# A change to a kernel

A Trainium2 kernel in Tile. Each change is traced through the code before it is run; then its result is given, and at the end why.

## The inputs

From the reference program:

~~~python
D_MODEL = 1024
BATCH = 1
SEQ = 256
DEPTH = 2
DEC_BATCH = 8
DEC_SEQ = 4
PAST_LEN = 2048
PAGE_SIZE = 128
HEAD_DIM = 128
DN_HEADS = 4
DN_DK = HEAD_DIM
DN_DV = HEAD_DIM
DN_QKV = 2 * DN_HEADS * DN_DK + DN_HEADS * DN_DV
CONV_W = 4
RET_HEADS = 4
RET_DK = HEAD_DIM
RET_DV = HEAD_DIM
RET_WIDTH = RET_HEADS * RET_DV
ROPE_BASE = 10000.0
ML_HEADS = 4
ML_DK = HEAD_DIM
ML_DV = HEAD_DIM
ML_WIDTH = ML_HEADS * ML_DV
D_FF = 4 * D_MODEL
CHUNK = 64
DEEPNORM_ALPHA = (2 * DEPTH) ** 0.25
DEEPNORM_BETA = (8 * DEPTH) ** -0.25
LN_EPS = 1e-5
RMS_EPS = 1e-6
PROJ_SIZES = (DN_QKV, DN_HEADS * DN_DV, DN_HEADS, DN_HEADS,
              RET_HEADS * RET_DK, RET_HEADS * RET_DK, RET_WIDTH, RET_WIDTH,
              ML_HEADS * ML_DK, ML_HEADS * ML_DK, ML_WIDTH, ML_WIDTH, ML_HEADS, ML_HEADS,
              3 * D_MODEL)
PROJ_WIDTH = sum(PROJ_SIZES)
kernel_name = 'hybrid_deltanet_retention_mlstm_step'
~~~

The reference program's inputs, by name, type and shape:

~~~text
x_prompt: float32 [1, 256, 1024]
x_sample: float32 [8, 4, 1024]
state_dn_conv: float32 [2, 8, 3, 1536]
state_dn_S: float32 [2, 8, 4, 128, 128]
state_ret_R: float32 [2, 8, 4, 128, 128]
state_ml_C: float32 [2, 8, 4, 128, 128]
state_ml_n: float32 [2, 8, 4, 128]
state_ml_m: float32 [2, 8, 4]
w_in: float32 [2, 1024, 9232]
dn_conv_w: float32 [2, 4, 1536]
dn_A_log: float32 [2, 4]
dn_dt_bias: float32 [2, 4]
dn_norm_w: float32 [2, 128]
ml_i_bias: float32 [2, 4]
ml_f_bias: float32 [2, 4]
ml_norm_w: float32 [2, 512]
w_br_a: float32 [2, 512, 1024]
w_br_b: float32 [2, 512, 1024]
w_br_c: float32 [2, 512, 1024]
w_out: float32 [2, 1024, 1024]
ln1_g: float32 [2, 1024]
ln1_b: float32 [2, 1024]
w_ff1: float32 [2, 1024, 4096]
w_ff2: float32 [2, 4096, 1024]
ln2_g: float32 [2, 1024]
ln2_b: float32 [2, 1024]
~~~

## The kernel

This version passes the check below. Parts that the changes do not touch are left out, as marked.

~~~python
from contextlib import nullcontext
import numpy as np
import concourse.bass as bass
import concourse.tile as tile
from concourse import mybir
from concourse._compat import with_exitstack
F32 = mybir.dt.float32
F32R = mybir.dt.float32r
BF16 = mybir.dt.bfloat16
I32 = mybir.dt.int32
AF = mybir.ActivationFunctionType
ALU = mybir.AluOpType
AX = mybir.AxisListType
PSUM = bass.MemoryType.PSUM
DRAM = bass.MemoryType.DRAM
AHEAD_IN = (0, 0, 0, 0, 1, 2, 3, 4, 5)
AHEAD_FF = (0, 0, 0, 0, 0, 0, 0, 0, 5)
GROUP = 3
FILL_C = (3, 3, 2, 3)
FILL_T = (12, 8, 8)
FILL_M = (4, 4, 4)
FILL_Q = (72, 8, 8, 2)
FILL_X = (8, 11, 10, 9, 8, 8, 10, 10, 9)
P = 128
D = 1024
T = 288
TP = 256
NB = 8
NS = 4
H = 4
L = 2
DFF = 4096
ALPHA = (2 * L) ** 0.25
LN_EPS = 1e-5
RMS_EPS = 1e-6
PAST = 2048
BIG = 1e30
SEG = {}
# ... lines 39 to 44 left out
CVW = 315
SB0 = 259
CONST = {}
_W = 0
# ... lines 49 to 54 left out
CONST_W = _W
def host_consts():
    c = np.zeros((P, CONST_W), np.float32)
    def put(n, a):
        o, s = CONST[n]
        c[:, o:o + s] = a
# ... lines 61 to 63 left out
    pos = np.concatenate([np.arange(TP), np.tile(PAST + np.arange(NS), NB)]).astype(np.float32)
# ... lines 65 to 81 left out
    same = (hh[:, None] == hh[None, :]) & (bb[:, None] == bb[None, :])
# ... lines 83 to 116 left out
    stk = np.zeros((P, 10))
    for i, (hi, lo) in enumerate((((0, 2), (1,)), ((0, 1), (2,)))):
        stk[:, 2 * i + 1] = np.isin(part, lo)
        stk[:, 2 * i] = np.isin(part, hi) - 1.0 * np.isin(part, lo)
    stk[:, 4], stk[:, 5] = b2 == 0, b2 == 1
    for h in range(H):
# ... lines 123 to 137 left out
    eye16 = np.tile(np.eye(16, dtype=np.float32).reshape(1, 256), (72, 1))
    return c, m.reshape(P, -1), sel, lgam, np.eye(P, dtype=np.float32), eye16
CHUNKS = ("dq", "dk", "dv", "z", "rq", "rk", "rv", "rg", "mq", "mk", "mv", "mo", "g")
# ... lines 141 to 145 left out
VECS = {}
_V = 0
# ... lines 148 to 151 left out
VEC_W = _V
def tiles_of(w, kt, cw):
    l, k, n = w.shape
    w = w.reshape(l, k // (kt * P), kt, P, n // cw, cw)
    return np.ascontiguousarray(w.transpose(0, 1, 4, 3, 2, 5)).reshape(l, k // (kt * P), n // cw, P, kt * cw)
# ... lines 157 to 180 left out
    def put(n, a):
        o, s = VECS[n]
        v[:, :, o:o + s] = a
# ... lines 184 to 197 left out
    c, m, sel, _, eye, eye16 = host_consts()
    d.update({"c_f32": c, "c_msk": m, "c_sel": sel, "c_id": eye, "c_eye": eye16})
    return d
OUTS = (("y", (P, 8 * T)), ("o_conv", (L, P, 12 * 27)), ("p_S", (L, P, 512)), ("p_R", (L, P, 512)),
# ... lines 202 to 209 left out
    ps = [asc(r[k].reshape(L, P, H, P).transpose(0, 2, 1, 3)).reshape(L, 1, H, P, P) for k in ("p_S", "p_R", "p_C")]
# ... lines 211 to 218 left out
def tile_trunk(ctx, tc, a):
    nc = tc.nc
    GAM4 = host_consts()[3]
    V, S, G, PE, SP = nc.vector, nc.scalar, nc.gpsimd, nc.tensor, nc.sync
    def pool(name, bufs, **k):
        return ctx.enter_context(tc.tile_pool(name=name, bufs=bufs, **k))
    cp = pool("cp", 1)
    wp = pool("wp", 4)
    xp = pool("xp", 1)
# ... lines 228 to 235 left out
    def nm(s):
        cnt[0] += 1
        return f"{s}_{cnt[0]}"
    def B(name, dt=F32):
        return bp.tile([P, 1260], dt, tag="B", name=nm(name))
    def u9(tl):
        return tl[:, :1152].rearrange("p (u s) -> p u s", s=P)
    def h4(tl):
        return tl[:, :1152].rearrange("p (h t) -> p h t", t=T)
    def HT(name, dt=F32):
        return hp.tile([P, 512], dt, tag="H", name=nm(name))
    def R(name, dt=F32):
        return rp.tile([P, T], dt, tag="R", name=nm(name))
    def PX(name):
        return pmx.tile([P, 512], F32, tag="px", name=nm(name))
    def PM(name):
        return pmm.tile([P, 512], F32, tag="pm", name=nm(name))
    def K(name, *shape, dt=F32, bufs=None):
        kw = {} if bufs is None else {"bufs": bufs}
        return kp.tile([P] + list(shape), dt, tag=name, name=nm(name), **kw)
    XF = xp.tile([P, 8, T], F32, tag="XF", name=nm("XF"))
    XH = xp.tile([P, 8, T + 2], F32R, tag="XH", name=nm("XH"))
    XL = xp.tile([P, 8, T + 2], F32R, tag="XL", name=nm("XL"))
    ones = cp.tile([P, P], F32, name="ones")
    V.memset(ones, 1.0 / 128.0)
    QM = [cp.tile([P, H, T], F32, name=f"QM{i}") for i in range(2)]
    for m_ in QM:
        G.memset(m_, 0.0)
    RB = cp.tile([P, T], F32R, name="RB")
    V.memset(RB.bitcast(F32), 0.0)
    vec = cp.tile([P, L, VEC_W], F32, name="vec")
    ident = cp.tile([P, P], F32, name="ident")
    cst = cp.tile([P, CONST_W], F32, name="cst")
    msk = cp.tile([P, 7, P], BF16, name="msk")
    selr = cp.tile([P, 8], F32, name="selr")
    sel = cp.tile([P, 8], F32R, name="sel")
    def C(n):
        o, s_ = CONST[n]
        return cst[:, o:o + s_]
    def VEC(l, n_, i, n=1):
        o = VECS[n_][0] + i
        return vec[:, l, o:o + n]
    def split(dst_h, dst_l, src, scale=None):
        if scale is None:
            S.copy(dst_h, src)
            V.tensor_tensor(dst_l, src, dst_h.bitcast(F32), op=ALU.subtract)
        else:
            S.activation(dst_h, src, AF.Copy, scale=scale)
            V.scalar_tensor_tensor(dst_l, src, scale, dst_h.bitcast(F32), op0=ALU.mult, op1=ALU.subtract)
    class Stream:
        def __init__(self, blocks, KT):
            self.blocks, self.KT, self.after = list(blocks), KT, None
            self.ready = []
        def get(self, where="W", parts=1):
            if not self.ready:
                KT = self.KT
                sw = 1024 // KT
                r = wp.tile([P, KT, sw], F32, tag="wr", name=nm("wr"))
                blk = self.blocks.pop(0).rearrange("p (k c) -> p k c", k=KT)
                ks = [slice(i * KT // parts, (i + 1) * KT // parts) for i in range(parts)]
                for k in ks:
                    SP.dma_start(r[:, k, :], blk[:, k, :])
                if where == "W":
                    hi = wp.tile([P, KT, sw], F32R, tag="wh", name=nm("wh"), bufs=3)
                    lo = wp.tile([P, KT, sw], F32R, tag="wl", name=nm("wl"), bufs=3)
                else:
                    hi, lo = (B(n_, F32R)[:, :1024].rearrange("p (k c) -> p k c", k=KT) for n_ in ("bh", "bl"))
                for k in ks:
                    S.copy(hi[:, k, :], r[:, k, :])
                    with nullcontext() if self.after is None else tc.issue_after(self.after):
                        V.tensor_tensor(lo[:, k, :], r[:, k, :], hi[:, k, :].bitcast(F32), op=ALU.subtract)
                self.ready = [(hi[:, :, q:q + P], lo[:, :, q:q + P]) for q in range(0, sw, P)]
            return self.ready.pop(0)
    def mm3(ps, hi, lo, xh, xl, start=True, stop=True):
        KT = len(xh)
        for k in range(KT):
            PE.matmul(ps, hi[:, k, :], xh[k], start=start and k == 0, stop=False)
            PE.matmul(ps, hi[:, k, :], xl[k], start=False, stop=False)
            PE.matmul(ps, lo[:, k, :], xh[k], start=False, stop=stop and k == KT - 1)
    def mm3_group(pss, tiles, xh, xl, ks=range(8)):
        for k in ks:
            for ps, (hi, lo) in zip(pss, tiles):
                PE.matmul(ps, hi[:, k, :], xh[k], start=k == 0, stop=False)
                PE.matmul(ps, hi[:, k, :], xl[k], start=False, stop=False)
                PE.matmul(ps, lo[:, k, :], xh[k], start=False, stop=k == 7)
    def rsqrt(out, x, shape):
        f = (lambda n_: K(f"{n_}{shape[0]}", *shape))
        y, t_ = f("rsy"), f("rst")
        V.tensor_scalar(y.bitcast(I32), x.bitcast(I32), 1, None, op0=ALU.logical_shift_right)
        V.tensor_scalar(y.bitcast(I32), y.bitcast(I32), -1, 0x5F1FFFF9, op0=ALU.mult, op1=ALU.add)
        V.tensor_tensor(t_, y, y, op=ALU.mult)
        V.tensor_tensor(t_, t_, x, op=ALU.mult)
        V.tensor_scalar(t_, t_, -0.703952253, 0.703952253 * 2.38924456, op0=ALU.mult, op1=ALU.add)
        V.tensor_tensor(y, y, t_, op=ALU.mult)
        V.tensor_tensor(t_, y, y, op=ALU.mult)
        V.tensor_tensor(t_, t_, x, op=ALU.mult)
        u_ = f("rsu")
        V.tensor_scalar(u_, t_, 0.375, -1.25, op0=ALU.mult, op1=ALU.add)
        V.tensor_tensor(u_, u_, t_, op=ALU.mult)
        V.scalar_tensor_tensor(out, u_, 1.875, y, op0=ALU.add, op1=ALU.mult)
    def bc(col, n):
        return col.unsqueeze(2).to_broadcast([col.shape[0], col.shape[1], n])
    def bcm(m, n):
        return m.unsqueeze(1).to_broadcast([P, n, m.shape[1]])
    GRP = ((0, 4), (4, 8), (8, 9))
    def transpose9(src_p, src_s, evac):
        for g, (u0, u1) in enumerate(GRP):
            ps = PX("tp")
            for u in range(u0, u1):
                src = src_p(u // 4, u % 4) if u < 8 else src_s
                PE.transpose(ps[:, (u - u0) * P:(u - u0 + 1) * P], src, ident)
            evac(u0, u1, ps[:, :(u1 - u0) * P].rearrange("p (u s) -> p u s", s=P))
    ps = PX("warm")
    for _ in range(14):
        PE.matmul(ps[:, :T], RB[:, :P], RB, start=True, stop=True)
    first_st, dv_st = (Stream([a["w_in"][0, CH0[n_] + i] for i in range(4)], 8) for n_ in ("dk", "dv"))
    for q in range(4):
        SP.dma_start(XF[:, 2 * q:2 * q + 2, :],
                     a["xT"].rearrange("p (f t) -> p f t", t=T)[:, 2 * q:2 * q + 2, :])
        split(XH[:, 2 * q:2 * q + 2, :T], XL[:, 2 * q:2 * q + 2, :T], XF[:, 2 * q:2 * q + 2, :])
        if q == 0:
            tiles0 = [first_st.get("B", 2)]
    def in_stream(l, seg, n):
        return Stream([a["w_in"][l, CH0[seg] + i] for i in range(n)], 8)
    def gate_weights(l):
        gw = R("gw")[:, :TP].rearrange("p (k c) -> p k c", k=8)
        SP.dma_start(gw.rearrange("p k c -> p (k c)"), a["w_gate"][l])
        return gw
    def prefetch_in(l):
        sk, sv = in_stream(l, "dk", 4), in_stream(l, "dv", 4)
        got, gw = [], []
        def at(f):
            if f == 2:
                gw.append(gate_weights(l))
            n = AHEAD_IN[f]
            while len(got) < n:
                got.append((sk if len(got) < 4 else sv).get("B"))
            return got[:GROUP], (got[GROUP:], sv, gw[0] if gw else None)
        return at
    tiles0 += [first_st.get("B", 2), first_st.get("B", 2)]
    first = [], None
    SP.dma_start(vec.rearrange("p l v -> p (l v)"), a["vec"])
    for hi, lo in tiles0:
        ps = PM("pj")
        mm3(ps[:, :T], hi, lo, [XH[:, k, :T] for k in range(8)], [XL[:, k, :T] for k in range(8)])
        first[0].append(ps[:, :T])
    first = first[0], ([first_st.get("B"), dv_st.get("B")], dv_st, gate_weights(0))
    for l in range(L):
        xh = [XH[:, k, :T] for k in range(8)]
        xl = [XL[:, k, :T] for k in range(8)]
        later = []
        def tick(n=1):
            while later and n:
                later.pop(0)()
                n -= 1
        def proj(seg, fn, st=None, done=(), n=4):
            st = in_stream(l, seg, n) if st is None else st
            for j in range(n):
                if j < len(done):
                    fn(j, done[j])
                    continue
                hi, lo = st.get()
                ps = PM("pj")
                mm3(ps[:, :T], hi, lo, xh, xl)
                fn(j, ps[:, :T])
                tick()
        class Filler:
            def __init__(self, seg, ev):
                self.st, self.ev, self.j, self.k = in_stream(l, seg, 4), ev, 0, 0
                self.done = self.then = None
            def __call__(self, n, ms=None):
                ms = 3 * n if ms is None else ms
                if self.j == 4 and self.then:
                    return self.then(0, ms)
                ins = None
                while ms and self.j < 4:
                    if self.k == 0:
                        self.w, self.ps = self.st.get(), PM("pj")
                    k, i = divmod(self.k, 3)
                    ins = PE.matmul(self.ps[:, :T], self.w[i // 2][:, k, :], (xh, xl, xh)[i][k], start=self.k == 0,
                                    stop=self.k == 23)
                    self.k, ms = self.k + 1, ms - 1
                    if self.k == 24:
                        self.ev(self.j, self.ps[:, :T])
                        self.j, self.k = self.j + 1, 0
                        tick()
                        if self.j == 4:
                            if self.done:
                                self.done()
                            if self.then:
                                ins = self.then(0, ms) or ins
                            return ins
                return ins
        def paced(fill, ms, f):
            if not ms:
                return f()
            with tc.issue_after(pe_last[0].ins):
                ins = fill(0, ms)
            with tc.issue_after(ins.ins) if ins is not None else nullcontext():
                return f()
        pe_last = [None]
        tiles, st_dv, gw = first[1]
        tiles = tiles + [st_dv.get()]
        if l == 0:
            c0 = CONST["cos"][0]
            SP.dma_start(cst[:, :c0], a["c_f32"][:, :c0])
            SP.dma_start(ident, a["c_id"])
            SP.dma_start(selr, a["c_sel"])
            G.dma_start(msk, a["c_msk"].rearrange("p (m s) -> p m s", s=P))
            V.tensor_copy(sel, selr)
        pss = [PX("pj2") for _ in tiles]
        mm3_group([p_[:, :T] for p_ in pss], tiles, xh, xl)
        pss = [p_[:, :T] for p_ in pss]
        def silu_gate(seg, fill=False):
            ZG = h4(B("ZG"))
            def ev(j, ps):
                S.activation(ZG[:, j, :], ps, AF.Tanh, scale=0.5)
                V.scalar_tensor_tensor(ZG[:, j, :], ZG[:, j, :], 1.0, ps, op0=ALU.add, op1=ALU.mult)
            if fill:
                return ZG, Filler(seg, ev)
            proj(seg, ev)
            return ZG
        def tproj(seg, scale=None, fill=False):
            X_ = h4(B(seg))
            def ev(j, ps):
                if scale is None:
                    S.copy(X_[:, j, :], ps)
                else:
                    S.activation(X_[:, j, :], ps, AF.Copy, scale=scale)
            if fill:
                return X_, Filler(seg, ev)
            proj(seg, ev)
            return X_
        def sample_of(X_, name):
            s_ = K(name, H, 32, bufs=1)
            V.tensor_copy(s_, X_[:, :, TP:T])
            return s_.rearrange("p h t -> p (h t)")
        def rotary(X_):
            Y_ = h4(B("rot"))
            SP.dma_start(Y_[0:64], X_[64:128])
            SP.dma_start(Y_[64:128], X_[0:64])
            V.tensor_tensor(X_, X_, bcm(C("cos"), 4), op=ALU.mult)
            V.tensor_tensor(Y_, Y_, bcm(C("sin"), 4), op=ALU.mult)
            V.tensor_tensor(X_, X_, Y_, op=ALU.add)
            return X_
# ... lines 481 to 483 left out
        def conv_group(gi, seg, st=None, done=()):
            CV = B("CV")
# ... lines 486 to 490 left out
            def ev(j, ps):
                S.copy(cv[:, j, 3:SB0], ps[:, :TP])
                S.copy(cvs[:, j, :, 3:7], ps[:, TP:T].rearrange("p (b t) -> p b t", t=NS))
# ... lines 494 to 498 left out
            CO = B("CO")
# ... lines 500 to 513 left out
        GT = R("GT")
        ps = PX("gate")
# ... lines 516 to 520 left out
        ps = PX("gate")
# ... lines 522 to 536 left out
        G.memset(RS2, 0.0)
        S.activation(RS1[0:4], GT[0:4], AF.Tanh, scale=0.5)
        V.tensor_scalar(RS1[0:4], RS1[0:4], 0.5, 0.5, op0=ALU.mult, op1=ALU.add)
        U = R("U")
        V.tensor_scalar(U, GT, C("sgn"), None, op0=ALU.mult)
        E_ = R("E")
        S.activation(E_, U, AF.Abs)
        S.activation(E_, E_, AF.Exp, scale=-1.0)
        den = R("den")
        V.tensor_scalar(den, E_, 2.0, None, op0=ALU.add)
        V.reciprocal(den, den)
        V.tensor_tensor(E_, E_, den, op=ALU.mult)
        s2 = den
        V.tensor_tensor(s2, E_, E_, op=ALU.mult)
        pl = R("pl")
        V.tensor_scalar(pl, s2, 1.0 / 13, None, op0=ALU.mult)
        for d_ in (11, 9, 7, 5, 3):
            V.scalar_tensor_tensor(pl, pl, 1.0 / d_, s2, op0=ALU.add, op1=ALU.mult)
        V.scalar_tensor_tensor(pl, pl, 1.0, E_, op0=ALU.add, op1=ALU.mult)
        V.tensor_scalar(U, U, 0.0, None, op0=ALU.max)
        V.scalar_tensor_tensor(U, pl, 2.0, U, op0=ALU.mult, op1=ALU.add)
        V.tensor_scalar(U, U, sc, None, op0=ALU.mult)
        CS = R("CS")
        V.tensor_tensor_scan(CS, C("rm"), U, 0.0, op0=ALU.mult, op1=ALU.add)
        Fr, gc = CS[32:36], CS[64:68]
        IT = R("IT")
        V.tensor_copy(IT[32:36], GT[96:100])
        ar = RS1[32:36]
        V.tensor_tensor(ar, IT[32:36], Fr, op=ALU.subtract)
        ax_ = IT[32:36]
        V.tensor_copy(ax_, ar)
        V.tensor_scalar(ax_[:, 0:1], ax_[:, 0:1], 0.0, None, op0=ALU.max)
        V.tensor_tensor(ax_[:, TP::NS], ax_[:, TP::NS], VEC(l, "mrow", 0, NB)[32:36], op=ALU.max)
        Mt = R("M")
        Mr = Mt[32:36]
        V.tensor_tensor_scan(Mr, C("mrst")[32:36], ax_, 0.0, op0=ALU.add, op1=ALU.max)
        V.tensor_copy(RS1[64:68], gc)
        V.scalar_tensor_tensor(RS1[96:100], Fr, -1.0, Mr, op0=ALU.mult, op1=ALU.subtract)
        LB = R("LB")
        def s84(ap):
            return ap[:, TP:T].rearrange("p (b t) -> p b t", t=NS)
        g_p = gc[:, :TP].rearrange("p (c t) -> p c t", t=P)
        V.tensor_copy(LB[64:68, :TP].rearrange("p (c t) -> p c t", t=P), g_p[:, :, P - 1:P].to_broadcast([4, 2, P]))
        V.tensor_copy(s84(LB[64:68]), s84(gc)[:, :, 3:4].to_broadcast([4, NB, NS]))
        V.tensor_copy(LB[32:36, :TP], Mr[:, TP - 1:TP].to_broadcast([4, TP]))
        V.tensor_copy(s84(LB[32:36]), s84(Mr)[:, :, 3:4].to_broadcast([4, NB, NS]))
        V.tensor_tensor(RS2[32:36], LB[64:68], gc, op=ALU.subtract)
        V.tensor_tensor(RS2[64:68], ar, LB[32:36], op=ALU.subtract)
        V.tensor_tensor(s84(RS2[96:100]), VEC(l, "mrow", 0, NB)[32:36].unsqueeze(2).to_broadcast([4, NB, NS]), s84(Mr),
                        op=ALU.subtract)
        mo_ = K("mo", 9)
        V.tensor_tensor(mo_[32:36, 0:1], Fr[:, TP - 1:TP], Mr[:, TP - 1:TP], op=ALU.add)
        V.tensor_tensor(mo_[32:36, 1:9], Fr[:, TP + 3::NS], Mr[:, TP + 3::NS], op=ALU.add)
        rc_ = R("rc")
        V.tensor_copy(rc_[0:4], gc)
        V.tensor_copy(rc_[64:68], Mr)
        for q in (0, 64):
            S.copy(RB[q:q + 4], rc_[q:q + 4])
            V.tensor_tensor(RB[q + 32:q + 36], rc_[q:q + 4], RB[q:q + 4].bitcast(F32), op=ALU.subtract)
        rq = rotary(tproj("rq"))
        rk, fill = tproj("rk", fill=True)
        rv, fill.then = tproj("rv", fill=True)
        fill.done = lambda: rotary(rk)
        rqs = sample_of(rq, "cs0")
        dr = K("dr", 2, NB, H)
        dv_ = K("drv", NB)
        V.memset(dv_, 0.0)
        S.activation(dv_[64:68], gc[:, TP + 3::NS], AF.Exp)
        V.tensor_tensor(dv_[32:36], VEC(l, "mrow", 0, NB)[32:36], Mr[:, TP + 3::NS], op=ALU.subtract)
        S.activation(dv_[32:36], dv_[32:36], AF.Exp)
        for i in range(2):
            V.tensor_tensor(dr[:, i], C("dsel").rearrange("p (i b h) -> p i b h", i=2, b=NB)[:, i],
                            dv_.unsqueeze(2).to_broadcast([P, NB, H]), op=ALU.mult)
        fill(FILL_C[0])
        ps = PX("dec")
        PE.matmul(ps[:, :64], ones, dr.rearrange("p i b h -> p (i b h)"), start=True, stop=True)
        fill(FILL_C[1])
        DEC = K("DEC", 2, 32)
        V.tensor_scalar(DEC.rearrange("p i x -> p (i x)"), ps[:, :64], 128.0, None, op0=ALU.mult)
        COL = K("COL", 8, 9)
        ps = PX("colp")
        for i, RS in enumerate((RS1, RS2)):
            for c in range(2):
                PE.transpose(ps[:, (2 * i + c) * P:(2 * i + c + 1) * P], RS[:, c * P:(c + 1) * P], ident)
        for i in range(2):
            for c in range(2):
                V.tensor_copy(COL[:, 4 * i:4 * i + 4, 4 * c:4 * c + 4],
                              ps[:, (2 * i + c) * P:(2 * i + c + 1) * P].rearrange("p (y x) -> p y x", x=32)[:, :, 0:4])
        fill(FILL_C[2])
        ps = PX("cols")
        for i, RS in enumerate((RS1, RS2)):
            rep = K("rep", 4, 32)
            V.tensor_copy(rep, RS[:, TP:T].unsqueeze(1).to_broadcast([P, 4, 32]))
            PE.transpose(ps[:, i * P:(i + 1) * P], rep.rearrange("p r t -> p (r t)"), ident)
        fill(FILL_C[3])
        for h in range(H):
            V.tensor_copy(COL[32 * h:32 * h + 32, :, 8:9],
                          ps[32 * h:32 * h + 32, :2 * P].rearrange("p (y x) -> p y x", x=32)[:, :, h:h + 1])
        rep = K("rep", 4, 32)
        V.tensor_copy(rep.rearrange("p q (r s) -> p q r s", s=8),
                      RS2[:, TP:T].rearrange("p (q s) -> p q s", s=8).unsqueeze(2).to_broadcast([P, 4, 4, 8]))
        PE.transpose(ps[:, 2 * P:3 * P], rep.rearrange("p r t -> p (r t)"), ident)
        WX = K("WX", 2, H)
        S.activation(WX, ps[:, 2 * P:3 * P].rearrange("p (y x) -> p y x", x=32)[:, 1:3, 0:H], AF.Exp)
        EC = K("EC", 6, 9)
        S.activation(EC, COL[:, 2:8, :], AF.Exp)
        beta, acol, gcol = COL[:, 0, :], COL[:, 1, :], COL[:, 2, :]
        egc, emm, egl, ekw, ews = EC[:, 0, :], EC[:, 1, :], EC[:, 3, :], EC[:, 4, :], EC[:, 5, :]
        cd = K("cd", 3, 9)
        ngc, hb, be = cd[:, 0, :], cd[:, 1, :], cd[:, 2, :]
        V.tensor_scalar(ngc, gcol, -1.0, None, op0=ALU.mult)
        V.tensor_scalar(hb, beta, 0.5, None, op0=ALU.mult)
        V.tensor_tensor(be, beta, egc, op=ALU.mult)
        fill(FILL_T[0])
        ssqk = K("ssqk", 2, 9)
        co, cs_ = conv["dk"]
        KP, KS = u9(B("KP")), u9(B("KS"))
        def ev_k(u0, u1, ps):
            S.activation(KS[:, u0:u1], ps, AF.Square)
            if u0 < 8:
                V.tensor_tensor(KP[:, u0:u1], ps, bc(egl[:, u0:u1], P), op=ALU.mult)
        transpose9(lambda c, h: co[:, h, c * P:(c + 1) * P], cs_, ev_k)
        V.tensor_reduce(ssqk[:, 1], KS, axis=AX.X, op=ALU.add)
        rqk = K("rqk", 2, 9)
        V.tensor_scalar(ssqk[:, 1], ssqk[:, 1], 4.0 * RMS_EPS, None, op0=ALU.add)
        rsqrt(rqk[:, 1], ssqk[:, 1], [9])
        bsc = K("bsc", 2, 9)
        hbr, br2 = bsc[:, 0, :], bsc[:, 1, :]
        V.tensor_tensor(hbr, hb, rqk[:, 1], op=ALU.mult)
        V.tensor_tensor(br2, rqk[:, 1], rqk[:, 1], op=ALU.mult)
        V.tensor_tensor(be, be, br2, op=ALU.mult)
        V.tensor_tensor(br2, br2, beta, op=ALU.mult)
        def kt(u):
            return cs_ if u == 8 else co[:, u % 4, (u // 4) * P:(u // 4 + 1) * P]
        fill(FILL_T[1])
        co_v, cs_v = conv["dv"]
        R9 = u9(B("R9"))
        transpose9(lambda c, h: co_v[:, h, c * P:(c + 1) * P], cs_v,
                   lambda u0, u1, ps: V.tensor_tensor(R9[:, u0:u1], ps, bc(hbr[:, u0:u1], P), op=ALU.mult))
        fill(FILL_T[2])
        co_q, cs_q = conv["dq"]
        QS = u9(B("QS"))
        transpose9(lambda c, h: co_q[:, h, c * P:(c + 1) * P], cs_q,
                   lambda u0, u1, ps: S.activation(QS[:, u0:u1], ps, AF.Square))
        V.tensor_reduce(ssqk[:, 0], QS, axis=AX.X, op=ALU.add)
        V.tensor_scalar(ssqk[:, 0], ssqk[:, 0], 4.0 * RMS_EPS, None, op0=ALU.add)
        rsqrt(rqk[:, 0], ssqk[:, 0], [9])
        V.tensor_scalar(rqk[:, 0], rqk[:, 0], float(P) ** -0.5, None, op0=ALU.mult)
        def mm4(name, lhs, rhs, u0=0, u1=4):
            ps = PX(name)
            for u in range(u0, u1):
                pe_last[0] = PE.matmul(ps[:, (u - u0) * P:(u - u0 + 1) * P], lhs(u), rhs(u), start=True, stop=True)
            return ps[:, :(u1 - u0) * P].rearrange("p (u s) -> p u s", s=P)
        def row_blocks():
            r_ = h4(B("RBD", F32R))
            V.tensor_tensor(r_, RB.bitcast(F32).unsqueeze(1).to_broadcast([P, H, T]),
                            selr[:, 0:4].unsqueeze(2).to_broadcast([P, H, T]), op=ALU.mult)
            return r_
        RBD = row_blocks()
        def rowmask(base, m, c):
            ps = PX("rm")
            if m is not None:
                PE.matmul(ps, msk[:, 0, :], bcm(msk[:, m, :], 4), start=True, stop=False)
            PE.matmul(ps.rearrange("p (h t) -> p h t", t=P), sel[:, base:base + 1].to_broadcast([P, P]),
                      RBD[:, :, c * P:(c + 1) * P], start=m is None, stop=True)
            return ps.rearrange("p (h t) -> p h t", t=P)
        def rowmask_s(base, m):
            ps = PX("rms")
            PE.matmul(ps[:, :P], msk[:, 0, :], msk[:, m, :], start=True, stop=False)
            PE.matmul(ps[:, :P].rearrange("p (h t) -> p h t", t=32), sel[:, base:base + 1].to_broadcast([P, P]),
                      RBD[:, :, TP:T], start=False, stop=True)
            return ps[:, :P]
        E2, E1 = u9(B("E2")), u9(B("E1"))
# ... lines 710 to 720 left out
        ps = rowmask_s(4, 4)
        S.activation(E2[:, 8], ps, AF.Exp, bias=ngc[:, 8:9])
        ps = rowmask_s(4, 5)
        S.activation(E1[:, 8], ps, AF.Exp, bias=gcol[:, 8:9], scale=-1.0)
        MM = E1
# ... lines 726 to 737 left out
        ps = PX("KQs")
        PE.matmul(ps[:, :P], cs_, cs_q, start=True, stop=True)
        V.tensor_tensor(E2[:, 8], E2[:, 8], ps[:, :P], op=ALU.mult)
        PT = E2
        md = dp.tile([P, 9, P], F32, tag=f"md{l}", name=f"md{l}")
        qd = dp.tile([8, 16, 9, 16], F32, tag=f"qd{l}", name=f"qd{l}")
        SP.dma_start(md, MM)
        MC = R("MC")[:, :256].rearrange("p (i j) -> p i j", j=16)
        XC = R("XC")[:, :256].rearrange("p (i j) -> p i j", j=16)
# ... lines 747 to 749 left out
        TC = R("TC")
# ... lines 751 to 764 left out
        def qmask(qs_ap, i):
            m_ = QM[i]
            V.tensor_copy(m_.rearrange("p h (b w) -> p h b w", w=36)[:, :, :, 0:NS],
                          qs_ap.rearrange("p (h b t) -> p h b t", h=H, b=NB))
            return m_
        def load_state(name, q, w=P):
            t_ = B("S")[:, :8 * w]
            SP.dma_start(t_, a[name][l, q])
            return t_.rearrange("p (i v) -> p i v", v=w)
        def cross(ps, qm, st, q, w=P):
            for i in range(8):
                b, h = 2 * q + i // 4, i % 4
                PE.matmul(ps[32 * h:32 * h + 32, :w], qm[:, h, 32 * b:32 * b + 32], st[:, i, :],
                          start=b == 0, stop=b == NB - 1, tile_position=(0, 32 * h))
# ... lines 779 to 797 left out
        def kexp(src):
            return stack(src, 0).rearrange("p (h k) -> p h k", h=H)
        def vexp(src, w):
            v_ = stack(src, 1, w).rearrange("p (h v) -> p h v", h=H)
            m_ = B("vx", F32R)[:, :1024].rearrange("p (h b v) -> p h b v", h=H, b=2)
            for b_ in range(2):
                S.activation(m_[:, :, b_, :], v_.bitcast(F32), AF.Copy, scale=C("stk")[:, 4 + b_:5 + b_])
            return m_
        def update(sts_, kx, vx, dec, out):
            sts_ = [t_[:, :, :P] for t_ in sts_]
            s4s = [t_.rearrange("p (b h) v -> p b h v", h=H) for t_ in sts_]
            def half(hh):
                pss = [PX("up") for _ in range(4)]
                ins = None
                for h in (2 * hh, 2 * hh + 1):
                    for q in (3, 2, 1, 0):
                        with tc.issue_after(ins.ins) if ins is not None else nullcontext():
                            ins = PE.matmul(pss[q][:, (h % 2) * TP:(h % 2) * TP + TP], kx[32 * q:32 * q + 32, h, :],
                                            vx[32 * q:32 * q + 32, h].rearrange("p b v -> p (b v)"),
                                            start=True, stop=True, tile_position=(32 * q, 0))
# ... lines 818 to 823 left out
            def scale(q):
                for b in range(2):
                    for h in range(H):
                        i = 8 * q + 4 * b + h
                        S.activation(s4s[q][:, b, h, :], s4s[q][:, b, h, :], AF.Copy, scale=dec[:, i:i + 1])
# ... lines 829 to 843 left out
        def finish(OT, sig, gate, w, bi, u0, u1):
            n = u1 - u0
            O_ = OT[:, u0:u1]
            OB = OBs[bi] = gate
# ... lines 848 to 881 left out
        RK = u9(B("RK"))
        transpose9(lambda c, h: rk[:, h, c * P:(c + 1) * P], rks,
                   lambda u0, u1, ps: V.tensor_tensor(RK[:, u0:u1], ps, bc(C("kdec")[:, u0:u1], P), op=ALU.mult))
        def blocks3(kt, ks, qt, qs, evac):
            for i, (s_, t_) in enumerate(((0, 0), (1, 1), (0, 1))):
                evac(i, mm4("sc", lambda u: kt[:, u, s_ * P:(s_ + 1) * P], lambda u: qt[:, u, t_ * P:(t_ + 1) * P]))
            ps = PX("scs")
            PE.matmul(ps[:, :P], ks, qs, start=True, stop=True)
            evac(3, ps[:, :P].unsqueeze(1))
        RP = [HT("RP").rearrange("p (u s) -> p u s", s=P) for _ in range(3)] + [K("RPs", 1, P)]
# ... lines 892 to 894 left out
        RV = u9(B("RV"))
# ... lines 896 to 898 left out
        OR = u9(B("OR"))
        ps = mm4("o0", lambda u: RP[0][:, u], lambda u: RV[:, u])
        S.copy(OR[:, 0:4], ps)
        ps = PX("o1")
        for h in range(H):
            PE.matmul(ps[:, h * P:(h + 1) * P], RP[2][:, h], RV[:, h], start=True, stop=False)
            PE.matmul(ps[:, h * P:(h + 1) * P], RP[1][:, h], RV[:, 4 + h], start=False, stop=True)
        S.copy(OR[:, 4:8], ps.rearrange("p (u s) -> p u s", s=P))
        gg, fill = silu_gate("rg", True)
        fin_rp = finish(OR, None, gg, None, 1, 0, 8)
        ps = PX("R2")
# ... lines 910 to 916 left out
        ps = PX("rcr")
# ... lines 918 to 923 left out
        ps = PX("ros")
# ... lines 925 to 927 left out
        zg, fill = silu_gate("z", True)
        zfill = fill
        mq, fill.then = tproj("mq", fill=True)
# ... lines 931 to 933 left out
        QL = u9(B("QL"))
# ... lines 935 to 946 left out
        NT = E32
# ... lines 948 to 952 left out
        def solve(c, R0):
# ... lines 954 to 958 left out
            X = V0
            for it in range(3):
# ... lines 961 to 964 left out
                X = Xn
            return X
        fin_r()
        OT = u9(B("OT"))
        X0 = solve(0, R9[:, 0:4])
        ps = paced(fill, FILL_X[3], lambda: mm4("S1", lambda u: KP[:, u], lambda u: X0[:, u]))
        S1 = HT("S1").rearrange("p (u s) -> p u s", s=P)
        S.copy(S1, ps)
        ps = mm4("O0", lambda u: PT[:, u], lambda u: X0[:, u])
        S.copy(OT[:, 0:4], ps)
        ps = mm4("kS", lambda u: kt(4 + u), lambda u: S1[:, u])
# ... lines 976 to 978 left out
        ps = mm4("qS", lambda u: co_q[:, u, P:TP], lambda u: S1[:, u])
# ... lines 980 to 982 left out
        ps = paced(fill, FILL_X[8], lambda: mm4("O1", lambda u: PT[:, 4 + u], lambda u: X1[:, u]))
        V.tensor_tensor(OT[:, 4:8], qs_, ps, op=ALU.add)
        ps = mm4("S2", lambda u: KP[:, 4 + u], lambda u: X1[:, u])
# ... lines 986 to 1001 left out
        MK = u9(B("MK"))
        transpose9(lambda c, h: mk[:, h, c * P:(c + 1) * P], mks,
                   lambda u0, u1, ps: V.tensor_tensor(MK[:, u0:u1], ps, bc(ekw[:, u0:u1], P), op=ALU.mult))
        MP = [HT("MP").rearrange("p (u s) -> p u s", s=P) for _ in range(3)] + [K("MPs", 1, P)]
        RBD = row_blocks()
        for i, (s_, t_, m) in enumerate(((0, 0, 3), (1, 1, 3), (0, 1, None))):
            ps = rowmask(5, m, t_)
            for h in range(H):
                S.activation(MP[i][:, h], ps[:, h], AF.Exp, bias=acol[:, 4 * s_ + h:4 * s_ + h + 1], scale=-1.0)
        ps = rowmask_s(5, 6)
# ... lines 1012 to 1014 left out
        MV = B("MV")[:, :9 * W1].rearrange("p (u s) -> p u s", s=W1)
# ... lines 1016 to 1018 left out
        OM = u9(B("OM"))
        dn = K("dn", 9)
        def px3(name):
            return PX(name)[:, :3 * W1].rearrange("p (u s) -> p u s", s=W1)
# ... lines 1023 to 1025 left out
        terms = (((MP[0], 0),), ((MP[2], 0), (MP[1], 4)), ((MK, 0), (MK, 4)))
        for i, tm in enumerate(terms):
            for h in range(H):
                o_ = bk[i][:, h, :] if h < 3 else ps4[:, i, :]
                for n_, (m_, u0) in enumerate(tm):
                    PE.matmul(o_, m_[:, h + (u0 if i == 2 else 0)], MV[:, h + u0], start=n_ == 0,
                              stop=n_ == len(tm) - 1)
            o_, d_ = ((OM[:, 0:4], dn[:, 0:4]), (OM[:, 4:8], dn[:, 4:8]), (mo2, nn[:, 0:4]))[i]
            S.copy(o_[:, 0:3], bk[i][:, :, :P])
            V.tensor_copy(d_[:, 0:3], bk[i][:, :, P])
        for i, (o_, d_) in enumerate(((OM[:, 0:4], dn[:, 0:4]), (OM[:, 4:8], dn[:, 4:8]), (mo2, nn[:, 0:4]))):
            S.copy(o_[:, 3], ps4[:, i, :P])
            V.tensor_copy(d_[:, 3:4], ps4[:, i, P:W1])
        G.dma_start(a["p_C"][l], mo2.rearrange("p h v -> p (h v)"))
        def den_(u0, u1):
            S.activation(dn[:, u0:u1], dn[:, u0:u1], AF.Abs)
            V.tensor_tensor(dn[:, u0:u1], dn[:, u0:u1], emm[:, u0:u1], op=ALU.max)
            V.reciprocal(dn[:, u0:u1], dn[:, u0:u1])
# ... lines 1044 to 1061 left out
        MG = h4(B("mgate"))
        def ev_mo(j, ps):
            S.activation(MG[:, j, :], ps, AF.Tanh, scale=0.5)
            V.tensor_scalar(MG[:, j, :], MG[:, j, :], 1.0, VEC(l, "mln", j), op0=ALU.add, op1=ALU.mult)
        st_mo = in_stream(l, "mo", 4)
        def mo_tile(j):
            hi, lo = st_mo.get()
            ps = PM("pj")
            mm3(ps[:, :T], hi, lo, xh, xl)
            ev_mo(j, ps[:, :T])
        mo_tile(0)
        ps = PX("Xs")
# ... lines 1074 to 1077 left out
        ps = PX("Os")
        PE.matmul(ps[:, :P], PT[:, 8], Xs, start=True, stop=True)
        V.tensor_tensor(OT[:, 8], t2, ps[:, :P], op=ALU.add)
        ps = PX("XsT")
# ... lines 1082 to 1091 left out
        ps = PX("mcr")
# ... lines 1093 to 1099 left out
        ps = PX("mos")
# ... lines 1101 to 1106 left out
        MG_ = [h4(B("mg")) for _ in range(2)]
        for n_, (bi, wn) in enumerate(((1, "w_br_b"), (0, "w_br_a"), (2, "w_br_c"))):
            TG = [h4(B("tg")) for _ in range(2)]
            st = Stream([a["w_in"][l, CH0["g"] + 8 * bi + i] for i in range(8)], 8)
            for j in range(8):
                hi, lo = st.get()
                ps = PM("pg")
                mm3(ps[:, :T], hi, lo, xh, xl)
                S.activation(TG[j // 4][:, j % 4, :], ps[:, :T], AF.Tanh, scale=0.5)
                if n_ < 2:
                    tick()
                if n_ == 0 and j in (0, 1, 4):
                    {0: fin_d, 1: fin_mp, 4: fin_m}[j]()
            OH, OL = h4(B("OH", F32R)), h4(B("OL", F32R))
            split(OH, OL, OBs[bi])
            st = Stream([a[wn][l, i] for i in range(4)], 4)
            for j in range(8):
                hi, lo = st.get()
                ps = PM("br")
                mm3(ps[:, :T], hi, lo, [OH[:, k, :] for k in range(4)], [OL[:, k, :] for k in range(4)])
                gt = TG[j // 4][:, j % 4, :]
                mg = MG_[j // 4][:, j % 4, :]
                if n_ == 0:
                    V.scalar_tensor_tensor(mg, gt, 1.0, ps[:, :T], op0=ALU.add, op1=ALU.mult)
                else:
                    V.scalar_tensor_tensor(gt, gt, 1.0, ps[:, :T], op0=ALU.add, op1=ALU.mult)
                    V.tensor_tensor(mg, mg, gt, op=ALU.add)
        MH = [h4(B("mh", F32R)) for _ in range(2)]
        ML_ = [h4(B("ml", F32R)) for _ in range(2)]
        for f in range(8):
            split(MH[f // 4][:, f % 4, :], ML_[f // 4][:, f % 4, :], MG_[f // 4][:, f % 4, :], scale=0.5)
        def layer_norm(tiles, Y4, base0, shift, gname, bname, prefetch):
            nonlocal XF, XH, XL
            last = prefetch is None
            Ys = [Y4[f // 4][:, f % 4, :] for f in range(8)]
            Cb, sd, sq_ = R("Cb"), R("sd"), R("sqs")
            nXH = nXL = None
            nxt = None if last else prefetch()
            for f, ps in enumerate(tiles):
                y = Ys[f]
                if not last:
                    nxt(f)
                if f == 0:
                    base0(y, ps)
                    pc = PX("pc")
                    PE.matmul(pc[:, :T], ones, y, start=True, stop=True)
                    ins = S.copy(Cb, pc[:, :T])
                    bases = shift(Cb, ins.ins)
                    V.tensor_tensor(y, y, Cb, op=ALU.subtract)
                    V.tensor_copy(sd, y)
                    S.activation(sq_, y, AF.Square)
                    with tc.issue_after(ins.ins):
                        if gname == "ln1_g":
                            S.preload_act_table_set("natural_log_exp_and_others")
                    if not last:
                        nXH = xp.tile([P, 8, T + 2], F32R, tag="XH", name=nm("XH"))
                        nXL = xp.tile([P, 8, T + 2], F32R, tag="XL", name=nm("XL"))
                        gb = VEC(l, gname, 0, 16).rearrange("p (n f) -> p f n", n=2)
                        split(nXH[:, :, T:], nXL[:, :, T:], gb)
                else:
                    V.tensor_tensor(y, bases[f], ps, op=ALU.add)
                    t_ = R("sqt")
                    S.activation(t_, y, AF.Square)
                    if f < 7 or not last:
                        V.tensor_tensor(sd, sd, y, op=ALU.add)
                        V.tensor_tensor(sq_, sq_, t_, op=ALU.add)
                if f == 6:
                    p1, p2 = PX("p1"), PX("p2")
                    if last:
                        PE.matmul(p1[:, :T], ones, sd, start=True, stop=False)
                        PE.matmul(p2[:, :T], ones, sq_, start=True, stop=False)
                if not last:
                    split(nXH[:, f, :T], nXL[:, f, :T], y, scale=VEC(l, gname, f))
            if not last:
                nxt, nxt2 = nxt(8)
                pss = [(PM if i < 3 else PX)("g1") for i in range(len(nxt))]
                p_t = [p_[:, :T + 2] for p_ in pss]
                xh, xl = ([X_[:, k, :] for k in range(8)] for X_ in (nXH, nXL))
                mm3_group(p_t, nxt, xh, xl, range(1))
            if last:
                PE.matmul(p1[:, :T], ones, Ys[7], start=False, stop=True)
                PE.matmul(p2[:, :T], ones, t_, start=False, stop=True)
            else:
                PE.matmul(p1[:, :T], ones, sd, start=True, stop=True)
                PE.matmul(p2[:, :T], ones, sq_, start=True, stop=True)
            if not last:
                mm3_group(p_t, nxt, xh, xl, range(1, 8))
            mean, var, msq = sd, sq_, Cb
            S.activation(msq, p1[:, :T], AF.Square, scale=0.125)
            V.tensor_scalar(mean, p1[:, :T], 0.125, None, op0=ALU.mult)
            V.scalar_tensor_tensor(var, p2[:, :T], 0.125, msq, op0=ALU.mult, op1=ALU.subtract)
            V.tensor_scalar(var, var, 0.0, LN_EPS, op0=ALU.max, op1=ALU.add)
            r0, rstd = msq, R("rstd")
            S.activation(r0, var, AF.Ln)
            S.activation(r0, r0, AF.Exp, scale=-0.5)
            V.scalar_tensor_tensor(rstd, r0, -0.5, var, op0=ALU.mult, op1=ALU.mult)
            V.tensor_tensor(rstd, rstd, r0, op=ALU.mult)
            ins = V.scalar_tensor_tensor(rstd, rstd, 1.5, r0, op0=ALU.add, op1=ALU.mult)
            for y4 in Y4:
                V.tensor_tensor(y4, y4, bcm(mean, 4), op=ALU.subtract)
            nXF = xp.tile([P, 8, T], F32, tag="XF", name=nm("XF"))
            for f in range(8):
                y = Ys[f]
                V.tensor_tensor(y, y, rstd, op=ALU.mult)
                if not last:
                    S.activation(nXH[:, f, :T], y, AF.Identity, bias=VEC(l, bname, f), scale=VEC(l, gname, f))
                if f in ((0, 2, 4, 6) if last else (3, 5, 7)):
                    S.activation(nXF[:, f, :], y, AF.Identity, bias=VEC(l, bname, f), scale=VEC(l, gname, f))
                else:
                    V.tensor_scalar(nXF[:, f, :], y, VEC(l, gname, f), VEC(l, bname, f), op0=ALU.mult, op1=ALU.add)
                if not last:
                    V.tensor_tensor(nXL[:, f, :T], nXF[:, f, :], nXH[:, f, :T].bitcast(F32), op=ALU.subtract)
                else:
                    SP.dma_start(a["y"][:, f * T:(f + 1) * T], nXF[:, f, :])
            XF, XH, XL = nXF, nXH, nXL
            if last:
                return (None, None, None)
            vals = []
            for p_ in pss:
                wgb = K("wgb", 2, bufs=3)
                V.tensor_copy(wgb, p_[:, T:T + 2])
                u_ = R("u")
                V.scalar_tensor_tensor(u_, mean, wgb[:, 0:1], p_[:, :T], op0=ALU.mult, op1=ALU.subtract)
                V.tensor_tensor(u_, u_, rstd, op=ALU.mult)
                S.activation(u_, u_, AF.Identity, bias=wgb[:, 1:2], scale=-1.0)
                vals.append(u_)
            return vals, nxt2, ins.ins
        def out_tiles():
            mh = [MH[k // 4][:, k % 4, :] for k in range(8)]
            ml = [ML_[k // 4][:, k % 4, :] for k in range(8)]
            st = Stream([a["w_out"][l, i] for i in range(8)], 8)
            two = [st.get(), st.get()]
            pss = [PM("wo"), PM("wo")]
            mm3_group([p_[:, :T] for p_ in pss], two, mh, ml)
            for j in range(8):
                if j < 2:
                    ps = pss[j]
                else:
                    hi, lo = st.get()
                    ps = PM("wo")
                    mm3(ps[:, :T], hi, lo, mh, ml)
                yield ps[:, :T]
        def base_x(y, ps):
            V.scalar_tensor_tensor(y, XF[:, 0, :], ALPHA, ps, op0=ALU.mult, op1=ALU.add)
        def shift_x(Cb, ins):
            for f0, f1 in ((1, 3), (3, 5), (5, 8)):
                V.scalar_tensor_tensor(XF[:, f0:f1, :], XF[:, f0:f1, :], ALPHA, bcm(Cb, f1 - f0), op0=ALU.mult,
                                       op1=ALU.subtract)
            return [XF[:, f, :] for f in range(8)]
        def prefetch_ff():
            st = Stream([a["w_ff1"][l, i] for i in range(16)], 8)
            got = []
            def at(f):
                n = AHEAD_FF[f]
                while len(got) < n:
                    got.append(st.get("B"))
                return got[:GROUP], (got[GROUP:], st)
            return at
        YO = [h4(B("yo")) for _ in range(2)]
        pre, (pre2, ff_st), ff_after = layer_norm(out_tiles(), YO, base_x, shift_x, "ln1_g", "ln1_b", prefetch_ff)
        xh = [XH[:, k, :T] for k in range(8)]
        xl = [XL[:, k, :T] for k in range(8)]
        AC = [h4(B("ac")) for _ in range(2)]
        def ff_tiles():
            for half in range(2):
                FH = [h4(B("fh", F32R)) for _ in range(4)]
                FL = [h4(B("fl", F32R)) for _ in range(4)]
                def act(j, ps):
                    r_ = R("relu")
                    S.activation(r_, ps, AF.Relu)
                    V.scalar_tensor_tensor(r_, ps, 0.0, r_, op0=ALU.max, op1=ALU.mult)
                    split(FH[j // 4][:, j % 4, :], FL[j // 4][:, j % 4, :], r_)
                st = ff_st
                j0 = 0
                if half == 0:
                    tiles = pre2 + [st.get()]
                    st.after = ff_after
                    pss = [PX("f1") for _ in tiles]
                    mm3_group([p_[:, :T] for p_ in pss], tiles, xh, xl)
                    for j0, p_ in enumerate(pre + [p_[:, :T] for p_ in pss]):
                        act(j0, p_)
                    j0 += 1
                else:
                    st = Stream([a["w_ff1"][l, 16 + i] for i in range(16)], 8)
                for j in range(j0, 16):
                    if j == 8:
                        st.after = None
                    hi, lo = st.get()
                    ps = PM("f1")
                    mm3(ps[:, :T], hi, lo, xh, xl)
                    act(j, ps[:, :T])
                for f0 in range(0, 8, 2):
                    fs = (f0, f0 + 1)
                    pss = {f: PM("f2") for f in fs}
                    for kg in range(2):
                        for f in fs:
                            hi, lo = Stream([a["w_ff2"][l, 2 * half + kg, f]], 8).get()
                            mm3(pss[f][:, :T], hi, lo, [FH[2 * kg + k // 4][:, k % 4, :] for k in range(8)],
                                [FL[2 * kg + k // 4][:, k % 4, :] for k in range(8)], start=kg == 0, stop=kg == 1)
                            if kg == 0:
# ... lines 1307 to 1312 left out
        def base_ff(y, ps):
            V.tensor_tensor(y, y, ps, op=ALU.add)
        def shift_ff(Cb, ins):
            for i, f0, f1 in ((0, 1, 4), (1, 0, 4)):
                V.tensor_tensor(AC[i][:, f0:f1, :], AC[i][:, f0:f1, :], bcm(Cb, f1 - f0), op=ALU.subtract)
            return [AC[f // 4][:, f % 4, :] for f in range(8)]
# ... lines 1319 to 1321 left out
def kernel(**inputs):
    import concourse.bacc as _bacc
    from concourse.bass_utils import run_bass_kernel_spmd as _run
    nc = _bacc.Bacc("TRN2", target_bir_lowering=False, num_devices=1)
    arrays = {f"in_{n}": v for n, v in device_arrays(inputs).items()}
    a = {}
    for n, v in arrays.items():
        a[n[3:]] = nc.dram_tensor(n, v.shape, mybir.dt.from_np(v.dtype), kind="ExternalInput").ap()
    for n, shape in OUTS:
        a[n] = nc.dram_tensor(f"out_{n}", shape, F32, kind="ExternalOutput").ap()
    with tile.TileContext(nc) as tc:
        tile_trunk(tc, a)
    r = _run(nc, [arrays], core_ids=[0])
    return results_of({n: r.results[0][f"out_{n}"] for n, _ in OUTS})
~~~

## The check

Each version is built for the chip and then run in the instruction-level simulator with its race detector on. The run must end, and the outputs must be finite and agree with the reference within bounds. A version can fail by a data race, a semaphore race, a deadlock, NaN or inf, wrong values, a read of memory that it has not written, or a refusal by the build. The simulator fills memory that was never written with NaN and refuses most reads of bytes that still belong to an earlier tile. Tile gives a tile its slot at its first write; tiles of one tag take their slots in the order in which the code first writes them, while other ready work may be reordered; a deadlock over slots is found when the kernel is built.

## Change 1, to the kernel above

~~~diff
--- before.py
+++ after.py
@@ -317,7 +317,8 @@
             for ps, (hi, lo) in zip(pss, tiles):
                 PE.matmul(ps, hi[:, k, :], xh[k], start=k == 0, stop=False)
                 PE.matmul(ps, hi[:, k, :], xl[k], start=False, stop=False)
-                PE.matmul(ps, lo[:, k, :], xh[k], start=False, stop=k == 7)
+                ins = PE.matmul(ps, lo[:, k, :], xh[k], start=False, stop=k == 7)
+        return ins.ins
     def rsqrt(out, x, shape):
         f = (lambda n_: K(f"{n_}{shape[0]}", *shape))
         y, t_ = f("rsy"), f("rst")
@@ -345,9 +346,15 @@
                 src = src_p(u // 4, u % 4) if u < 8 else src_s
                 PE.transpose(ps[:, (u - u0) * P:(u - u0 + 1) * P], src, ident)
             evac(u0, u1, ps[:, :(u1 - u0) * P].rearrange("p (u s) -> p u s", s=P))
-    ps = PX("warm")
+    ps_w = PX("warm")
     for _ in range(14):
-        PE.matmul(ps[:, :T], RB[:, :P], RB, start=True, stop=True)
+        PE.matmul(ps_w[:, :T], RB[:, :P], RB, start=True, stop=True)
+    ZW = cp.tile([P, P], F32R, name="ZW")
+    V.memset(ZW.bitcast(F32), 0.0)
+    def hold(n, ins, out):
+        with tc.issue_after(ins):
+            for _ in range(n):
+                PE.matmul(out, ZW, XH[:, 0, :T], start=True, stop=True)
     first_st, dv_st = (Stream([a["w_in"][0, CH0[n_] + i] for i in range(4)], 8) for n_ in ("dk", "dv"))
     for q in range(4):
         SP.dma_start(XF[:, 2 * q:2 * q + 2, :],
@@ -375,9 +382,14 @@
     tiles0 += [first_st.get("B", 2), first_st.get("B", 2)]
     first = [], None
     SP.dma_start(vec.rearrange("p l v -> p (l v)"), a["vec"])
-    for hi, lo in tiles0:
+    for n_, (hi, lo) in enumerate(tiles0):
         ps = PM("pj")
-        mm3(ps[:, :T], hi, lo, [XH[:, k, :T] for k in range(8)], [XL[:, k, :T] for k in range(8)])
+        for k in range(8):
+            PE.matmul(ps[:, :T], hi[:, k, :], XH[:, k, :T], start=k == 0, stop=False)
+            PE.matmul(ps[:, :T], hi[:, k, :], XL[:, k, :T], start=False, stop=False)
+            ins = PE.matmul(ps[:, :T], lo[:, k, :], XH[:, k, :T], start=False, stop=k == 7)
+            if n_ == 0 and k == 1:
+                hold(8, ins.ins, ps_w[:, :T])
         first[0].append(ps[:, :T])
     first = first[0], ([first_st.get("B"), dv_st.get("B")], dv_st, gate_weights(0))
     for l in range(L):
@@ -607,8 +619,9 @@
         for i in range(2):
             V.tensor_tensor(dr[:, i], C("dsel").rearrange("p (i b h) -> p i b h", i=2, b=NB)[:, i],
                             dv_.unsqueeze(2).to_broadcast([P, NB, H]), op=ALU.mult)
-        fill(FILL_C[0])
+        ins = fill(FILL_C[0])
         ps = PX("dec")
+        hold(10, ins.ins, ps[:, 64:64 + T])
         PE.matmul(ps[:, :64], ones, dr.rearrange("p i b h -> p (i b h)"), start=True, stop=True)
         fill(FILL_C[1])
         DEC = K("DEC", 2, 32)
@@ -1190,7 +1203,8 @@
                 PE.matmul(p1[:, :T], ones, sd, start=True, stop=True)
                 PE.matmul(p2[:, :T], ones, sq_, start=True, stop=True)
             if not last:
-                mm3_group(p_t, nxt, xh, xl, range(1, 8))
+                ins = mm3_group(p_t, nxt, xh, xl, range(1, 8))
+                hold(9, ins, p2[:, :T])
             mean, var, msq = sd, sq_, Cb
             S.activation(msq, p1[:, :T], AF.Square, scale=0.125)
             V.tensor_scalar(mean, p1[:, :T], 0.125, None, op0=ALU.mult)
~~~

### Trace

1. The diff, in order.
- `mm3_group` now returns the `.ins` of its last matmul.
- The warm-up bank is renamed `ps_w`. `ZW`, a [128,128] F32R tile of 512 B per partition, is added to `cp` and zeroed. `hold(n, ins, out)` is added: n matmuls of `ZW` against `XH[:, 0, :T]` into `out`, inside `tc.issue_after(ins)`.
- The first projection loop is written out by hand. After k == 1 of tile 0 it calls `hold(8, ...)` on `ps_w`.
- Before the "dec" matmul, `hold(10, ...)` writes `ps[:, 64:64 + T]`.
- In `layer_norm`, when not last, `hold(9, ins, p2[:, :T])` follows the second `mm3_group`.

2. `mm3_group`'s return value. With `ks=range(8)`, `range(1)` or `range(1, 8)` and a non-empty list, the inner loop binds `ins` at least once. The other callers ignore the result. Nothing is left unbound.

3. `ZW` operands. `V.memset(ZW.bitcast(F32), 0.0)` writes all 128 columns before any `hold`. The stationary operand is [128,128] and the moving one is [128,288], both F32R in SBUF. The output has 288 fp32 columns, 1152 B, inside one 2 KiB bank. The operands are well formed, and the product is zero for finite `XH`.

4. First hold. Does `XH[:, 0, :T]` have a writer? At q == 0, `split(XH[:, 0:2, :T], ...)` writes slices 0 and 1, and k == 0 and 1 read the same slices. `ps_w` is the "warm" tile. The only PSUM tiles that the printed lines between it and this hold allocate are "pj" tiles from `pmm`, so no later "px" tile has been written. The open accumulation group is in a "pj" tile, another bank, so `start=True` in `ps_w` leaves its written-bits alone. The expanded loop issues the same three matmuls per k as `mm3`, with start at k == 0 and stop at k == 7.

5. Hold at "dec". `fill(FILL_C[0])` is `fill(3)`, so ms = 9. With `j == 0` and `k == 0` the loop issues 9 matmuls and returns the ninth, so `ins.ins` exists. The output columns are 64 to 351 of 512. Does the group interfere with the real result? The following matmul has `start=True, stop=True` over columns 0 to 63, and `DEC` reads only `ps[:, :64]`. Those columns are written after the hold, on the same queue. Per the Trainium skill's PSUM page, `first_mm` clears bits and not data, so no needed sum is lost. `XH` here is the current layer's input, still live for later projections. This place closes.

6. Hold in `layer_norm`: what does the name `XH` mean there? `hold` is a closure in `tile_trunk` and reads that function's `XH`. `layer_norm` declares `nonlocal XF, XH, XL` but rebinds them only at `XF, XH, XL = nXF, nXH, nXL`, which lies below the hold. The local `xh` list holds slices of `nXH`, but `hold` does not use it. So the nine matmuls read the old `XH` tile.

7. Where does the new tile live? The pool is `xp = pool("xp", 1)`. Both tiles are made with `tag="XH"` and no `bufs` override: `XH = xp.tile([P, 8, T + 2], F32R, tag="XH", ...)` and `nXH = xp.tile([P, 8, T + 2], F32R, tag="XH", ...)`. There is one slot. The first write of `nXH` is at f == 0, `split(nXH[:, :, T:], nXL[:, :, T:], gb)`, and it needs the slot that old `XH` holds.

8. When is old `XH` released? Its release depends on all its accessors. Before the change, the last readers in layer 0 were the matmuls of the branch gates, `mm3(ps[:, :T], hi, lo, xh, xl)` in the `n_` loop, all ahead of `layer_norm`. `out_tiles` reads `MH` and `ML_`, and `base_x` and `shift_x` read `XF`. Now the nine hold matmuls are readers too, so the slot frees only after the ninth.

9. Can the hold run before `nXH` is written? Its `issue_after(ins)` names the last matmul of `mm3_group(p_t, nxt, xh, xl, range(1, 8))`, which reads `xh[7] = nXH[:, 7, :]`. The hold must also follow the matmul on `sq_` into `p2`, by the write-after-write on that tile. So the edges are: first write of `nXH` waits for the release of old `XH`; the release waits for the hold; the hold waits for the `mm3_group` matmul; that matmul waits for the writes of `nXH`. This is a closed cycle in the first `layer_norm` call (l = 0, "ln1_g", `prefetch_ff` given, so not last). Reordering cannot open it, since every edge is a slot, data or explicit issue edge.

10. A second fault at the same place. `p2[:, :T]` holds the sum of squares from `PE.matmul(p2[:, :T], ones, sq_, start=True, stop=True)`, and it is read later by `V.scalar_tensor_tensor(var, p2[:, :T], 0.125, msq, ...)`. The hold, traced between them, overwrites these columns with zeros. `var` would become `-msq`, be clamped to 0 and then raised to `LN_EPS`. Values would be wrong, and in layer 1 possibly overflow, but only in a kernel that gets past step 9.

11. The parts of `finish`, `update` and `ff_tiles` left out do not bear on the slot cycle, whose edges are all printed.

12. Ranking. The cycle over the single "XH" slot is certain on every schedule and is met when the kernel is built, before any number is computed. The zeroed `p2` is certain too, but comes later. The forecast is a deadlock over slots: old `XH` is kept live by a matmul that must follow readers of its successor.

Verdict before the run: it deadlocks (chance of passing: 2 in 100).

### Result

The version deadlocked.

~~~text
DeadlockException: Deadlock detected!
Tile XH_698_4513 (needed by I-4515, InstTensorCopy from kernel.py::280) is waiting for a slot of tag 'XH' of pool 'xp' (bufs=1); all of that tag's slots are held by XH_2_85.
Tile wh_795_5133 (needed by I-5135, InstTensorCopy from kernel.py::304) is waiting for a slot of tag 'wh' of pool 'wp' (bufs=3); all of that tag's slots are held by wh_773_4950, wh_785_5061, wh_790_5097.
Tile wr_804_5203 (needed by I-5204, InstDMACopy from kernel.py::297) is waiting for a slot of tag 'wr' of pool 'wp' (bufs=4); all of that tag's slots are held by wr_784_5059, wr_789_5095, wr_794_5131, wr_799_5167.
If the tiles on a line above must be live at the same time, raise bufs= for their tag or give some of them another tag.
  line 1346, in kernel: with tile.TileContext(nc) as tc:
~~~

## Trying a fix

Steps 6 to 9 found this: `XH_698_4513` is `nXH`, whose first write, I-4515, waits for the one 'XH' slot held by `XH_2_85`, which the hold reads. A repair must read `nXH` instead and also spare the sums in `p2` (step 10); `pc` is already consumed.

~~~diff
--- before.py
+++ after.py
@@ -352,8 +352,9 @@
     ZW = cp.tile([P, P], F32R, name="ZW")
     V.memset(ZW.bitcast(F32), 0.0)
-    def hold(n, ins, out):
+    def hold(n, ins, out, x=None):
+        x = XH[:, 0, :T] if x is None else x
         with tc.issue_after(ins):
             for _ in range(n):
-                PE.matmul(out, ZW, XH[:, 0, :T], start=True, stop=True)
+                PE.matmul(out, ZW, x, start=True, stop=True)
     first_st, dv_st = (Stream([a["w_in"][0, CH0[n_] + i] for i in range(4)], 8) for n_ in ("dk", "dv"))
     for q in range(4):
@@ -1205,5 +1206,5 @@
             if not last:
                 ins = mm3_group(p_t, nxt, xh, xl, range(1, 8))
-                hold(9, ins, p2[:, :T])
+                hold(9, ins, pc[:, :T], nXH[:, 0, :T])
             mean, var, msq = sd, sq_, Cb
             S.activation(msq, p1[:, :T], AF.Square, scale=0.125)
~~~

The old `XH` again has no reader behind a reader of its successor, so its slot frees before `nXH` is written. `pc` was copied to `Cb` at f == 0, so zeros there cost nothing, and `p2` keeps its sums. `pc` now stays live beside `p1` and `p2`: three "px" tiles, while `update` already uses four at once. The later rewrite of `nXH[:, 0, :T]` waits for the holds. The remaining risk is a slot or space fault behind left-out lines, which looks small. Chance of passing: 88 in 100.

The patched version passed the check.

The run confirms that all three holds pass in the simulator; it was not run on a chip. The patch cures the fault and drops no hold. "A repair must read `nXH` instead" is too strong: the resident `RB`, also F32R and [128,288], could be the operand. No run tested the move to `pc` alone.

## Why change 1 failed

The deciding rule comes from the check's text and the pool's declaration: a tag with one slot passes to the next tile only after the last use of the earlier one, so no such use may be ordered behind a reader of the next. Before the change, every printed reader of old `XH` stood ahead of the first write of `nXH`, which protected these lines. A second rule holds for `p2`: a matmul with `start=True` overwrites its columns, so they must hold no result still to be read. It also clears the written-bits of the bank in the quadrants it writes, so no accumulation group may be open there.

On a chip. The build stops while the instructions are being ordered, so no program exists and nothing reaches a chip.

The trace in hindsight. The forecast was right. Steps 6 to 9 decided it, and they hold. Recounted: 3 × 3 = 9 filler matmuls, columns 64 to 351, and 288 × 4 = 1152 B. Step 10's second fault, zeros over the sum of squares in `p2`, was never reached by a run; the patched version does not have it. Its "possibly overflow" in layer 1 is a guess. Step 11 speaks of left-out lines, but the verdict does not need them.

To carry over. When an added instruction reads a tile through an outer name, check which tile the name means at that point. Check whether anything that it must follow, by issue order or by data, needs a later tile that can only take the slot of the tile read. Check also that its output columns hold no result still to be read and that its `start=True` meets no open accumulation group in that bank.
